# A change to a kernel

A Trainium2 kernel in raw Bass. Each change is traced through the code before it is run; then its result is given, and at the end why.

## The inputs

From the reference program:

~~~python
D_MODEL = 1024
BATCH = 1
SEQ = 256
DEPTH = 2
GRID_W = 64
CTX_LEN = 256
EPS = 1e-6
NEG_INF = -1e30
D_A = 1024
K_A = 3
N_HEADS = 8
N_KV = 2
HEAD_DIM = 128
GROUP = N_HEADS // N_KV
Q_W = N_HEADS * HEAD_DIM
KV_W = N_KV * HEAD_DIM
WINDOW = 128
BLOCK = 128
ROPE_THETA = 10000.0
D_C = 1024
K_C = 4
LRU_BLOCKS = 8
LRU_BS = D_C // LRU_BLOCKS
LRU_C = 8.0
D_D = 1024
K_D = 31
N_BRANCH = 4
D_FF = -(-8 * D_MODEL // (3 * 256)) * 256
SPLIT_SIZES = (D_A, D_A, D_A, Q_W, KV_W, KV_W, D_C, D_C, D_D, D_D, N_BRANCH * D_MODEL)
N_IN = 3 * D_A + Q_W + 2 * KV_W + 2 * D_C + 2 * D_D + N_BRANCH * D_MODEL
kernel_name = 'hybrid_parallel_dit_block'
_drawn_inputs = setup_inputs
def setup_inputs(seed: int = 0) -> dict:
    key = jax.random.key(seed)
    ks = iter(jax.random.split(key, 40))
    f32 = jnp.float32
    def nrm(shape, scale):
        return jax.random.normal(next(ks), shape, f32) * scale
    u = jax.random.uniform(next(ks), (DEPTH, 2, D_C), f32, 0.9, 0.999)
    s = u ** (1.0 / LRU_C)
    lam = jnp.log(s) - jnp.log1p(-s)
    return {
        'x': nrm((BATCH, SEQ, D_MODEL), 1.0),
        'c': nrm((BATCH, D_MODEL), 1.0),
        'ctx': nrm((BATCH, CTX_LEN, D_MODEL), 1.0),
        'c_ctx': nrm((D_MODEL,), 1.0),
        'w_mod': nrm((DEPTH, D_MODEL, 6 * D_MODEL), 0.5 * D_MODEL ** -0.5),
        'b_mod': nrm((DEPTH, 6 * D_MODEL), 0.02),
        'g_mix': 1.0 + nrm((DEPTH, D_MODEL), 0.02),
        'w_in': nrm((DEPTH, D_MODEL, N_IN), D_MODEL ** -0.5),
        'conv_a': nrm((DEPTH, K_A, D_A), K_A ** -0.5),
        'sink': nrm((DEPTH, N_HEADS), 0.5),
        'conv_c': nrm((DEPTH, K_C, D_C), K_C ** -0.5),
        'conv_c_b': nrm((DEPTH, D_C), 0.02),
        'lru_wa': nrm((DEPTH, 2, LRU_BLOCKS, LRU_BS, LRU_BS), LRU_BS ** -0.5),
        'lru_ba': nrm((DEPTH, 2, D_C), 0.02),
        'lru_wx': nrm((DEPTH, 2, LRU_BLOCKS, LRU_BS, LRU_BS), LRU_BS ** -0.5),
        'lru_bx': nrm((DEPTH, 2, D_C), 0.02),
        'lru_lam': lam,
        'conv_d': nrm((DEPTH, K_D, D_D), K_D ** -0.5),
        'conv_d_b': nrm((DEPTH, D_D), 0.02),
        'ln_d_g': 1.0 + nrm((DEPTH, D_D), 0.02),
        'ln_d_b': nrm((DEPTH, D_D), 0.02),
        'w_a_out': nrm((DEPTH, D_A, D_MODEL), D_A ** -0.5),
        'w_b_out': nrm((DEPTH, Q_W, D_MODEL), Q_W ** -0.5),
        'w_c_out': nrm((DEPTH, D_C, D_MODEL), D_C ** -0.5),
        'w_d_out': nrm((DEPTH, D_D, D_MODEL), D_D ** -0.5),
        'w_out': nrm((DEPTH, D_MODEL, D_MODEL), D_MODEL ** -0.5),
        'g_ffn': 1.0 + nrm((DEPTH, D_MODEL), 0.02),
        'w_ffn_in': nrm((DEPTH, D_MODEL, 2 * D_FF), D_MODEL ** -0.5),
        'w_ffn_out': nrm((DEPTH, D_FF, D_MODEL), D_FF ** -0.5),
        'g_final': 1.0 + nrm((D_MODEL,), 0.02),
    }
def setup_inputs(seed=0):
    import zlib
    import numpy as np
    out = dict(_drawn_inputs(seed))
    spreads = {}
    factors = {'g_mix': 3.714,
     'sink': 8.0,
     'lru_ba': 48.656,
     'lru_bx': 37.798,
     'conv_d_b': 38.489,
     'ln_d_g': 64.0,
     'ln_d_b': 64.0,
     'g_ffn': 7.502,
     'g_final': 8.419,
     'conv_c_b': 3.563}
    for name, (base, spread) in spreads.items():
        noise = np.random.default_rng([zlib.crc32(name.encode()), seed]).standard_normal(out[name].shape)
        drawn = base * np.exp(spread * noise) if base else spread * noise
        out[name] = jnp.asarray(drawn.astype(out[name].dtype))
    for name, factor in factors.items():
        out[name] = (out[name] * factor).astype(out[name].dtype)
    return out
~~~

## The kernel

This version passes the check below. Parts that the changes do not touch are left out, as marked.

~~~python
from contextlib import ExitStack
import numpy as np
import concourse.bass as bass
from concourse import mybir
P = 128
F32 = mybir.dt.float32
F32R = mybir.dt.float32r
ALU = mybir.AluOpType
ACT = mybir.ActivationFunctionType
AX = mybir.AxisListType
ds = bass.ds
DEPTH = 2
D = 1024
KC = D // P
# ... lines 15 to 28 left out
HALF = SLAB // 2
# ... lines 30 to 53 left out
            return conv_order()[first:first + shares[n]]
        first += sum(shares)
    raise KeyError(stage)
POOL_WHOLE = ("c_in", "kv", "q", "d_in", "c_out", "b_out", "a_cu", "a_b", "w_out")
WARM_UP = (2, 3)
GELU_C = 0.7978845608028654
GELU_A = 0.044715
NEG = -1e30
_cols, _at = {}, 0
for _name, _n in (("b_mod", 48), ("g_mix", 8), ("g_ffn", 8), ("conv_a", 24), ("conv_c", 32), ("conv_c_b", 8),
                  ("ba", 16), ("bx", 16), ("lam", 16), ("conv_d", 248), ("conv_d_b", 8), ("ln_g", 8), ("ln_b", 8),
                  ("g_final", 8), ("sink", 8)):
    _cols[_name] = _at
    _at += _n
NPRM = _at
STAGES = [("c_in", 8), ("kv", 2), ("q", 4), ("d_in", 8), ("c_out", 8), ("b_out", 8), ("a_cu", 8), ("a_b", 4),
          ("a_out", 8), ("d_out", 8), ("w_out", 4)]
for _f, _n in enumerate(FF_PARTS):
# ... lines 72 to 78 stand in the diff
    return 2 if w < 12 else 1
def unit_sums(w, c):
    return sum(unit_vectors(x) for x in range(w)) + c + 1
def unit_column(w, c):
    at = 0
    for lo, hi in UNIT_BATCHES:
        both = [x for x in range(lo, hi) if unit_vectors(x) == 2]
        if lo <= w < hi:
            return at + 16 * (w - lo if c == 0 else hi - lo + w - lo)
        at += 16 * (hi - lo + len(both))
    raise KeyError(w)
def batch_columns(j):
    lo, hi = UNIT_BATCHES[j]
    return unit_column(lo, 0), 16 * sum(unit_vectors(x) for x in range(lo, hi))
def pair_base(layer, stage):
    n = layer * LAYER_SLABS
    for name, k in STAGES:
        if name == stage:
# ... lines 97 to 102 left out
    def __init__(self, sem, names, base=0):
        self.sem = sem
# ... lines 105 to 108 left out
def build(nc, stream, modw, lruw, xT, cT, prm, rope, consts, outT):
    with ExitStack() as ctx:
# ... lines 111 to 119 left out
        S = sb("S", KC * NT)
# ... lines 121 to 142 left out
        PS = ctx.enter_context(nc.psum_tensor("PS", [P, 8, 512], F32))
# ... lines 144 to 148 left out
        def tmp(i, a=0, b=NT):
            return TMP[:, i * NT + a:i * NT + b]
# ... lines 151 to 190 left out
        def bank(b, w=NT, a=0):
            return PS[:, b, a:a + w]
        def seqs(ap, c):
# ... lines 194 to 220 left out
        def stage_sems(l):
# ... lines 222 to 224 left out
            def both(name, names, turns):
                a[name] = Steps(sem(name), names) if l == 0 else Steps(L[0][name].sem, names, turns * len(names.split()))
# ... lines 227 to 231 left out
            st("mod_v", f"b2 {first} m2 m3 m4 m5 a2 a3 m6 m7" if l == 0 else f"b2 {first} a2")
            for nm in ("n1", "n2"):
# ... lines 234 to 237 left out
            again("un_h", rows_of + " root")
# ... lines 239 to 270 left out
            st("di_v", "k0 m0 s0 n0 f0 k1 m1 s1 n1 f1 d0 r0 q0 d1 r1 q1 " + ("m2 s2 n2 f2 d2 r2 q2a q2" if ctx_unit else ""))
            st("di_s", " ".join(f"s{u}" for u in range(2 + ctx_unit)))
            st("di_p", " ".join(x for x, _ in ATTENTION[l] if x[0] in "to"))
            tiles = range(KC)
            st("ln_v", " ".join([f"a{k}" for k in tiles[1:]] + ["mu"] + [f"c{k}" for k in tiles] + [f"v{k}" for k in tiles[1:]]
                                + ["rstd", "n0"]
                                + [f"n{k} s{k - 1}" for k in tiles if k > 0] + [f"s{KC - 1}"]))
            st("ln_a", " ".join([f"q{k}" for k in tiles] + ["rms"] + [f"g{k}" for k in tiles]))
# ... lines 279 to 307 left out
        def seqs_of(l):
            return 2 if l == 0 else 1
        @block.sync
        def _(sp):
# ... lines 312 to 338 left out
            for l in range(DEPTH):
# ... lines 340 to 350 left out
                def loads(first, end):
                    cuts = [pair_base(l, name) + x for name, x in (("d_in", -1), ("c_out", -1), ("b_out", -1), (LAST_OUT, -1), (LAST_OUT, 1))]
                    edges = [first] + [x for x in cuts if first < x < end] + [end]
# ... lines 354 to 369 left out
                sp.wait_ge(fin_v, 1 + NX // P + (j + 1) * KC // 4)
                sp.dma_start(outT[:, part], CD[:, part]).then_inc(out_stored, 16)
            sp.wait_ge(out_stored, 64)
        @block.gpsimd
        def _(pool):
            def low(m, s, h, half=HALF):
                pool.wait_ge(hi_done[s], 2 * m + (h + 1))
                a, b = s * SLAB + h * half, s * SLAB + (h + 1) * half
                nc.gpsimd.tensor_tensor(WL[:, a:b], RAW[:, a:b], WH[:, a:b].bitcast(F32), ALU.subtract)\
                    .then_inc(lo_done[h][s], 1)
            for s in range(2):
                for h in range(2):
                    low(0, s, h)
            runs = [(0, 1, 0)]
            for l in range(DEPTH):
                for name, n in STAGES:
                    first, halves = pair_base(l, name) + 1, 0 if name == "c_in" else 2 if l == 0 or name in POOL_WHOLE else 1
                    if halves == runs[-1][2] and name != "ff_in0":
# ... lines 388 to 394 stand in the diff
                            pool.wait_ge(L[l][nm + "_a"].sem, KC + 1 + k * c_all + c + 1)
                            nh, nl = normed(nm)
# ... lines 397 to 404 stand in the diff
                    first += 1
                for l in range(DEPTH):
                    if l > 0 and first == pair_base(l, "kv") + 1:
                        norm_low(l, "n1", 2)
                end_of = end - (end - 1 in ff_first)
                cuts = [pair_base(l, LAST_OUT) + x for l in range(DEPTH) for x in (0, 2)]
                edges = [first] + [x for x in cuts if first < x < end_of] + [end_of]
                for lo, hi in zip(edges, edges[1:]):
                    with pool.Fori(lo, hi) as m:
                        for s in range(2):
                            for h in range(halves):
                                low(m, s, h, SHORT if lo in cuts[::2] else HALF)
                if end - 1 in ff_first:
# ... lines 418 to 425 stand in the diff
        @block.tensor
        def _(pe):
            def mm(out, lhs, rhs, start, stop):
                return nc.tensor.matmul(out, lhs, rhs, start=start, stop=stop)
            def begin(m, s, halves=2, free=1):
                for h in range(halves):
                    pe.wait_ge(lo_done[h][s], m + 1)
                pe.wait_ge(slab_out[s], m + free)
            def second_half(m, s):
                pe.wait_ge(lo_done[1][s], m + 1)
            def products(s, t, z, w, k, nk=KC):
                zh, zl, at = z
                out = bank(2 * s + t, w)
                a = s * SLAB + k * 2 * P + t * P
                wh, wl = WH[:, a:a + P], WL[:, a:a + P]
                mm(out, wh, row(zh, k, w, at), k == 0, False)
                mm(out, wh, row(zl, k, w, at), False, False)
                return mm(out, wl, row(zh, k, w, at), False, k == nk - 1)
            def norm_row_high(k, l, nm, c_all):
                pe.wait_ge(L[l][nm + "_a"].sem, KC + 1 + (k + 1) * c_all)
# ... lines 446 to 448 left out
            def norm_row(k, l, nm, c_all):
                pe.wait_ge(L[l][nm + "_h"].sem, norm_lows(k, c_all - 1, c_all, False))
                if norm_lows(k, c_all - 1, c_all, True):
                    pe.wait_ge(L[l][nm + "_g"].sem, norm_lows(k, c_all - 1, c_all, True))
            def slab(m, s, ops, nk=KC, before=None, ready=None, order=(0, 1), halves=2, between=None, free=1):
                begin(m, s, halves, free)
                if ready is not None:
# ... lines 456 to 469 left out
                if before is not None and ops[0][0] is not H:
# ... lines 471 to 481 left out
                for j, t in enumerate(order):
                    z, w = ops[t]
                    for k in range(nk):
                        if before is not None and z is not H:
# ... lines 486 to 490 left out
                    if j == 0 and between is not None:
                        between()
            def stage(l, name, ops, nk=KC, before=None, pairs=None, ready=None):
                b = pair_base(l, name)
                first, end = pairs or (0, dict(STAGES)[name] // 2)
# ... lines 496 to 502 left out
                if end > first:
                    with pe.Fori(first, end) as i:
# ... lines 505 to 525 left out
                last.then_inc(mod_cols, 1)
            H, Z, Z2 = (HH, HL, 0), (ZH, ZL, 0), (ZH, ZL, NX)
            FH, FZ = (ZH, ZL, 0), (HH, HL, 0)
            def unscaled_slab(m, l):
                a, vectors = L[l], range(seqs_of(l))
                uh, ul = a["un_h"], a["un_l"]
                begin(m, 0, 1)
                for k in range(KC):
                    name = f"k{k}c{vectors[-1]}"
                    pe.wait_ge(uh.sem, uh.at(0, name))
                    pe.wait_ge(ul.sem, ul.at(0, name))
                    if k == KC // 2:
                        second_half(m, 0)
                    for t in range(2):
                        wh, wl = weights_of(0, t, k)
                        for c in vectors:
                            out = ubank(t, c, NX + 2)
                            mm(out, wh, urow(HH, k, c, NX + 2), k == 0, False)
                            mm(out, wh, urow(HL, k, c, NX + 2), False, False)
# ... lines 545 to 554 stand in the diff
                for k in tiles_:
                    pe.wait_ge(L[l][nm + "_a"].sem if l < DEPTH else fin_a, k + 1)
                    last = token_sums(row(S, k, w), w, False, k == KC - 1)
                return last
            def token_sums(squares, w, start, stop):
                for c in range(w // P):
                    last = mm(bank(7, 1, c), squares[:, c * P:(c + 1) * P], ONES[:, 0:1], start and c == 0, stop and c == w // P - 1)
                return last
            def spread(scaled, w):
                for c in range(w // P):
                    pe.wait_ge(scaled, 1 + c + 1)
                    last = mm(bank(7, P, c * P), ONES, tmp(1, c * P, (c + 1) * P), True, True)
                return last
            def keep_warm(count):
                for _ in range(count):
                    mm(bank(0, 2 * P), ONES, CST[:, 0:2 * P], True, True)
            def stage_and_sums(l, name, nk, before, after, nm, w, wo):
                b = pair_base(l, name)
                for n in range(4):
                    i, s = n // 2, n % 2
                    z = Z if name == "w_out" else FZ
                    slab(i + b, s, [(z, wo), (z, wo)], nk, before if n == 0 else None, halves=1,
                         between=None)
                    if (l, name, n) == (0, "w_out", 2):
                        unit_columns(1)
                if nm == "n2":
# ... lines 581 to 631 left out
            for l in range(DEPTH):
                a = L[l]
                W = seqs_of(l) * NX
# ... lines 635 to 755 left out
                stage_and_sums(l, "w_out", KC, lambda k: pe.wait_ge(a["ws_v"].sem, k + 1), l, "n2", W, W)
                for f, nf in enumerate(FF_PARTS):
                    if f == 0:
                        b = pair_base(l, "ff_in0")
                        unscaled_slab(b, l)
                        slab(b, 1, [(FH, W), (FH, W)], ready=(l, "n2", seqs_of(l)), halves=1)
# ... lines 762 to 771 left out
        def _(act):
            def fn(out, in_, f, **kw):
                return nc.scalar.activation(out, in_, f, **kw)
            def high(m, s, halves=range(2), half=HALF):
                act.wait_ge(raw_loaded[s], 16 * m + 16)
                for h in halves:
                    x = slice(s * SLAB + h * half, s * SLAB + (h + 1) * half)
                    fn(WH[:, x], RAW[:, x], ACT.Copy).then_inc(hi_done[s], 1)
            def tiles(m, s, t=1):
                act.wait_ge(tile_done[s], 2 * m + (t + 1))
# ... lines 782 to 787 left out
            def mod_copy(q, u):
                act.wait_ge(mod_used[1], u + 1)
                fn(MROW[q % 2], bank(5 + q % 2, NX), ACT.Copy).then_inc(mod_copied, 1)
            def stage(l, name, body, some=None, rows_first=False, opening=None):
                b, pairs = pair_base(l, name), dict(STAGES)[name] // 2
                last = (l, name) == (DEPTH - 1, STAGES[-1][0])
                def one(i, s, more=True, high_first=True, half=HALF):
                    if more:
                        tiles(i + b, s)
                    if high_first and more:
                        high(i + (b + 1), s, half=half)
                    all_out(act, l, name)
                    body(2 * i + s, s, i + b)
                    if not high_first and more:
                        high(i + (b + 1), s, half=half)
                lo, hi = some or (0, pairs - last)
                hi -= rows_first
                if opening is not None:
                    opening(b)
                    one(0, 1)
                    lo = 1
                with act.Fori(lo, hi) as i:
                    for s in range(2):
                        one(i, s)
                if rows_first:
                    for s in range(2):
                        one(hi, s, high_first=s == 0, half=SHORT if b + pairs == pair_base(l, LAST_OUT) else HALF)
                if last:
                    for s in range(2):
                        one(pairs - 1, s, more=False)
            def norm_squares(l, nm, w, tiles_):
                for k in tiles_:
                    fn(row(S, k, w) if k else bank(7, w), row(X, k, w), ACT.Square)\
                        .then_inc(L[l][nm + "_a"].sem if l < DEPTH else fin_a, 1)
            def stage_and_squares(l, name, after, nm, w):
                b, end = pair_base(l, name), (l, name) == (DEPTH - 1, STAGES[-1][0])
# ... lines 824 to 837 stand in the diff
                    unscaled_high(l, range(KC - 2, KC))
            def unscaled_high(l, rows, shifts=False):
                a, vectors = L[l], range(seqs_of(l))
                if shifts:
                    act.wait_ge(a["mod_v"].sem, a["mod_v"].at(0, "a2" if l else "a3"))
                    for c in vectors:
                        fn(ushift(HH, c), shift_of(c), ACT.Copy).then_inc(a["un_h"].sem, 1)
                for k in rows:
                    for c in vectors:
                        fn(urow(HH, k, c), row(X, k, NX, c * NX), ACT.Identity, scale=AMP[:, (2 + c) * KC + k:(2 + c) * KC + k + 1])\
                            .then_inc(a["un_h"].sem, 1)
            def norm_root(l, nm, c_all):
                na, np_ = L[l][nm + "_a"].sem, L[l][nm + "_p"].sem
                act.wait_ge(np_, 1)
                fn(tmp(0, 0, c_all * NX // P), bank(7, c_all * NX // P), ACT.Sqrt, scale=1.0 / D, bias=EPSC).then_inc(na, 1)
                diagonals(L[l][nm + "_v"].sem, c_all * NX // P)
            def diagonals(inverse, m):
                act.wait_ge(inverse, 1)
                for c in range(m):
                    fn(tmp(1, c * P, (c + 1) * P), IDENT, ACT.Identity, scale=tmp(0, m + c, m + c + 1)).then_inc(inverse, 1)
            def norm_high(l, nm, shift, c_all, some=None, between=None):
                na, nv = L[l][nm + "_a"].sem, L[l][nm + "_v"].sem
                rounded = normed(nm)[0]
                for k in some or range(KC):
                    for c in range(c_all):
                        act.wait_ge(nv, 1 + (0 if some else c_all * NX // P) + k * c_all + c + 1)
                        gp = not some and on_gpsimd(k, c, c_all)
                        src = row(S, k, NX, c * NX) if some or gp else scratch(nm, k, c)
                        bias = MOD[:, c * 48 + shift + k:c * 48 + shift + k + 1]
                        ins = fn(row(rounded, k, NX, c * NX), src, ACT.Identity, bias=bias)
                        if gp:
                            ins = fn(src, src, ACT.Identity, bias=bias)
                        ins.then_inc(na, 1)
                    if k in (between or {}):
                        between[k]()
# ... lines 873 to 892 left out
            high(0, 0)
            for p in range(MOD_FIRST // 2):
                mod_copy(p, p)
                norm_high(0, "n1", 0, 2, range(2 * p, 2 * p + 2))
            for l in range(DEPTH):
                a = L[l]
                C = seqs_of(l)
                W = C * NX
                if l > 0:
                    norm_root(l, "n1", 2)
                    high(pair_base(l, "c_in"), 1)
                    norm_high(l, "n1", 0, 2)
                else:
                    high(0, 1)
# ... lines 907 to 910 left out
                def front(n):
                    s, m = n % 2, b + n // 2
                    act.wait_ge(tile_done[s], 2 * m + 1)
                    fn(padded(n, 2), seqs(bank(2 * s), 2), ACT.Copy).then_inc(fa.sem, 1)
                    tiles(m, s)
# ... lines 916 to 921 left out
                def gelu(n):
                    s = n % 2
                    act.wait_ge(fv.sem, fv.at(n, "p"))
                    fn(seqs(tmp(4, 0, W), C), padded(n, C), ACT.Tanh, scale=GELU_C * GELU_A).then_inc(fa.sem, 1)
                def decays(n):
# ... lines 927 to 929 left out
                    for j, name in enumerate(("r", "i")):
                        for d in range(2):
                            out = lru(n, 2 * d + j)
                            fn(seqs(out, 2) if d else ctx_first(out), seqs(bank(4 + 2 * d + j), 2), ACT.Tanh, scale=0.5,
# ... lines 934 to 939 left out
                def z_high(n):
                    act.wait_ge(a["ci_r"].sem, a["ci_r"].at(n, "y"))
                    fn(row(ZH, n, W), lru(n, 5, W), ACT.Copy).then_inc(a["ci_h"].sem, 1)
                for n in range(KC):
# ... lines 944 to 947 left out
                    high(m + 1, s)
# ... lines 949 to 953 left out
                def swapped(source, home):
                    for q in range(4):
                        to, at = slice(32 * q, 32 * q + 32), slice(32 * (q ^ 1), 32 * (q ^ 1) + 32)
                        last = fn(PS[to, home, 0:NT].rearrange("p (t n) -> p t n", t=2), source[at, :, 0:NX], ACT.Copy)
                    return last
                b = pair_base(l, "kv")
                tiles(b, 0)
                for t in range(2):
                    fn(KR[t], bank(t), ACT.Copy).then_inc(*((slab_out[0], 1) if t else (ks.sem, 1)))
                act.wait_ge(slab_out[1], b + 1)
                high(b + 1, 0)
# ... lines 965 to 971 left out
                tiles(b, 1)
                for t in range(2):
                    fn(row(S, 4 + t), bank(2 + t), ACT.Copy).then_inc(*((slab_out[1], 1) if t else (ks.sem, 1)))
                high(b + 1, 1)
                roots(KC - 1)
                act.wait_ge(av.sem, av.at(KC - 1, "iu1"))
                for t in range(2):
                    fn(KT[t][:, NX:NT], KR[t][:, NX:NT], ACT.Copy).then_inc(ks.sem, 1)
# ... lines 980 to 983 left out
                def q_in(n, s, m):
# ... lines 985 to 990 left out
                    if l == 0:
                        for t in range(2):
                            fn(row(CD, 2 * n + t, NC, NX), bank(2 * s + t, NC, NX), ACT.Copy).then_inc(qs, 1)
# ... lines 994 to 997 left out
                def stage_q(n, s):
                    fn(row(S, 2 + s, W), row(CD, n, W), ACT.Copy).then_inc(a["di_qs"].sem, 1)
                for n in range(3):
                    tiles(b + n // 2, n % 2)
                    q_in(n, n % 2, b + n // 2)
                    high(b + n // 2 + 1, n % 2)
# ... lines 1004 to 1020 left out
                tiles(b + 1, 1)
                high(b + 2, 1)
# ... lines 1023 to 1029 left out
                def d_in(n, s, m, more=True):
                    def turned(u):
# ... lines 1032 to 1034 left out
                        fn(PT[u % 2], bank(4 + u), ACT.Copy).then_inc(da.sem, 1)
# ... lines 1036 to 1046 left out
                    if l > 0:
                        tiles(m, s)
                        high(m + 1, s)
                    act.wait_ge(dp.sem, dp.at(n, f"o{units - 1}"))
                    act.wait_ge(a["di_qs"].sem, n + 1)
                    fn(row(CD, n, W), bank(7, W), ACT.Copy).then_inc(da.sem, 1)
                    tiles(m, s)
                    fn(padded(n, C), seqs(bank(2 * s + 1, W), C), ACT.Tanh, scale=0.5).then_inc(da.sem, 1)
                    if l == 0:
                        high(m + 1, s)
# ... lines 1057 to 1061 left out
                if l:
                    b = pair_base(l, "c_out")
                    act.wait_ge(da.sem, da.at(KC - 1, "zh"))
                    for n in range(KC):
                        s, m = n % 2, b + n // 2
                        tiles(m, s)
                        high(m + 1, s)
                        all_out(act, l, "c_out")
                        gate("co")(n, s, m)
                        fn(row(ZH, n, W, NX), row(CD, n, W), ACT.Copy).then_inc(a["bz_h"].sem, 1)
                else:
                    stage(l, "c_out", gate("co"), some=(0, 3))
                    b = pair_base(l, "c_out") + 3
                    tiles(b, 0)
                    high(b + 1, 0)
# ... lines 1077 to 1079 left out
                    for k in range(KC):
                        fn(row(ZH, k, W), row(CD, k, W), ACT.Copy).then_inc(a["bz_h"].sem, 1)
                    tiles(b, 1)
                    gate("co")(KC - 1, 1, b)
                    high(b + 1, 1)
                stage(l, "b_out", gate("bo"))
                def a_cu(n, s, m):
                    sa, sv = a["ac_a"], a["ac_v"]
                    fn(tmp(s, 0, W), bank(2 * s, W), ACT.Copy).then_inc(sa.sem, 1)
# ... lines 1089 to 1091 left out
                    fn(row(ZH, n, W), tmp(2 + s, 0, W), ACT.Copy).then_inc(sa.sem, 1)
                stage(l, "a_cu", a_cu)
                def a_b(n, s, m):
                    for t in range(2):
# ... lines 1096 to 1099 left out
                        fn(row(ZH, 2 * n + t, W), bank(6 + t, W) if l else tmp(2 * s + t, 0, W), ACT.Copy).then_inc(a["ab_a"].sem, 1)
# ... lines 1101 to 1103 left out
                for k in range(KC):
                    act.wait_ge(lv.sem, lv.at(0, f"c{k}"))
                    fn(padded(k, C), seqs(row(CD, k, W), C), ACT.Square).then_inc(la.sem, 1)
# ... lines 1107 to 1111 left out
                if l:
                    tiles(b, 0)
                    gate("ao")(4, 0, b)
                    high(b + 1, 0, range(1))
                for k in range(KC):
                    act.wait_ge(lv.sem, max(lv.at(0, f"n{k}"), lv.at(0, f"s{k - 2}") if k > 1 else 0))
                    fn(bank(5 + k % 2, W), row(CD, k, W), ACT.Sigmoid, bias=par(l, "ln_b", k)).then_inc(la.sem, 1)
                    if k == KC // 2 and l == 0:
                        tiles(b, 0)
                        high(b + 1, 0)
                    if l and k == 1:
                        high(b + 1, 0, range(1, 2))
# ... lines 1124 to 1126 left out
                tiles(b, 1)
                high(b + 1, 1)
                gate("ao")(5, 1, b)
                b = pair_base(l, "a_out") + 3
                tiles(b, 0)
                high(b + 1, 0)
                gate("ao")(KC - 2, 0, b)
                act.wait_ge(tile_done[1], 2 * b + 1)
                for k in range(KC):
                    act.wait_ge(lv.sem, lv.at(0, f"s{k}"))
                    fn(row(ZH, k, W), row(CD, k, W), ACT.Copy).then_inc(a["ln_h"].sem, 1)
                tiles(b, 1)
                gate("ao")(KC - 1, 1, b)
                high(b + 1, 1)
                stage(l, "d_out", gate("do"), some=(0, 3))
                b = pair_base(l, "d_out") + 3
                for s in range(2):
                    if s:
                        act.wait_ge(tile_done[s], 2 * b + 1)
                        for k in range(KC - 1):
                            out_of(act, l, "d_out", k)
                            fn(row(ZH, k, W), row(S, k, W), ACT.Copy).then_inc(a["ws_a"].sem, 1)
                    tiles(b, s)
                    if s:
                        gate("do")(6 + s, s, b)
                        high(b + 1, s)
                    else:
                        high(b + 1, s)
                        gate("do")(6 + s, s, b)
                out_of(act, l, "d_out", KC - 1)
# ... lines 1157 to 1171 stand in the diff
                    def ff_in(n, s, m):
                        fn(tmp(s, 0, W), bank(2 * s, W), ACT.Sigmoid).then_inc(fa.sem, 1)
                        act.wait_ge(fv.sem, fv.at(n, "z"))
# ... lines 1175 to 1182 stand in the diff
                            last = fn(tmp(0, c * NX, (c + 1) * NX), ubank(0, c), ACT.Sigmoid, bias=SM[:, c:c + 1])
                        last.then_inc(fa.sem, 1)
                        act.wait_ge(fv.sem, fv.at(0, "z"))
                        fn(row(HH, 0, W), bank(7, W), ACT.Copy).then_inc(fa.sem, 1)
                    stage(l, f"ff_in{f}", ff_in, rows_first=True, opening=unscaled_in if f == 0 else None)
                    if f < len(FF_PARTS) - 1:
                        stage(l, f"ff_out{f}", lambda n, s, m: None)
                    else:
                        if l + 1 < DEPTH:
                            decay(l + 1)
                        stage_and_squares(l, f"ff_out{f}", l + 1, "n1", W)
            act.wait_ge(fin_p, 1)
            fn(tmp(0, 0, NX // P), bank(7, NX // P), ACT.Sqrt, scale=1.0 / D, bias=EPSC).then_inc(fin_a, 1)
            diagonals(fin_v, NX // P)
        @block.vector
        def _(dve):
            V = nc.vector
            def tt(out, x, y, op):
                return V.tensor_tensor(out, x, y, op)
            def stt(out, x, sc, y, op0, op1):
                return V.scalar_tensor_tensor(out, x, sc, y, op0, op1)
            def ts(out, x, s1, s2, op0, op1=None):
                return V.tensor_scalar(out, x, s1, s2, op0, op1) if op1 is not None else V.tensor_scalar(out, x, s1, None, op0)
            MUL, ADD, SUB, MAX = ALU.mult, ALU.add, ALU.subtract, ALU.max
            def stage(l, name, body, some=None, opening=None):
                b, pairs = pair_base(l, name), dict(STAGES)[name] // 2
                last = (l, name) == (DEPTH - 1, STAGES[-1][0])
                def one(i, s, more=True, half=HALF):
                    dve.wait_ge(tile_done[s], 2 * (i + b) + 2)
                    body(2 * i + s, s, i + b)
                    if l == DEPTH - 1 and more and name not in POOL_WHOLE:
                        low(i + (b + 1), s, half)
                lo, hi = some or (0, pairs - last)
                if opening is not None:
# ... lines 1217 to 1275 left out
            def low(m, s, half=HALF):
                dve.wait_ge(hi_done[s], 2 * m + 2)
                x = slice(s * SLAB + half, s * SLAB + 2 * half)
                tt(WL[:, x], RAW[:, x], WH[:, x].bitcast(F32), SUB).then_inc(lo_done[1][s], 1)
# ... lines 1280 to 1320 left out
            for l in range(DEPTH):
                a = L[l]
                C = seqs_of(l)
                W = C * NX
                mv = a["mod_v"]
                def modulation(j, lo, n, vectors=2):
                    dve.wait_ge(mod_cols, MOD_FIRST // 2 + j + 1)
                    for c in range(vectors):
                        tt(MOD[:, c * 48 + lo:c * 48 + lo + n[c]], PS[:, 4, c * n[0]:c * n[0] + n[c]],
                           par(l, "b_mod", lo, n[c]), ADD).then_inc(mv.sem, 1)
                def amplitudes(which, g, off, after, last, vectors=2):
                    dve.wait_ge(mv.sem, mv.at(0, after))
                    for c in range(vectors):
                        stt(AMP[:, (2 * which + c) * KC:(2 * which + c + 1) * KC],
                            MOD[:, c * 48 + off:c * 48 + off + KC], 1.0, par(l, g, 0, KC), ADD, MUL).then_inc(mv.sem, 1)
                    dve.wait_ge(mv.sem, mv.at(0, last))
                ts(BD2[:, :], par(l, "conv_d_b", 0, KC), 2.0, None, MUL).then_inc(mv.sem, 1)
                def inverse_root(nm, c_all):
                    dve.wait_ge(a[nm + "_a"].sem, KC + 1)
                    m = c_all * NX // P
# ... lines 1341 to 1375 left out
                else:
                    modulation(3, 0, (48, 16))
                    amplitudes(0, "g_mix", 8, "m1", "a1")
                    amplitudes(1, "g_ffn", 32, "a1", "a2", vectors=1)
                    dve.wait_ge(pads_cleared, 2)
                def norm(nm, which, shift, c_all):
                    na, nv, nh = a[nm + "_a"].sem, a[nm + "_v"].sem, a[nm + "_h"].sem
                    rounded, rest = normed(nm)
                    def scaled(k):
                        for c in range(c_all):
                            gp = on_gpsimd(k, c, c_all)
                            if k > 1 and not gp:
                                dve.wait_ge(nh, norm_lows(k - 2, c, c_all, False))
# ... lines 1389 to 1391 left out
                    def lows(k):
                        for c in [c for c in range(c_all) if not on_gpsimd(k, c, c_all)]:
                            dve.wait_ge(na, KC + 1 + k * c_all + c + 1)
# ... lines 1395 to 1405 left out
                def conv(out, src_at, n, c, name, taps, step, first_bias=None, some=None):
                    o = seqs(out, c)
                    for k in some or range(taps):
                        src, w = src_at(k - taps // 2), par(l, name, n + 8 * k)
                        if k == 0 and first_bias is not None:
# ... lines 1411 to 1425 left out
                def front(n):
# ... lines 1427 to 1438 left out
                    stt(padded(n, C), seqs(tmp(4, 0, W), C), 1.0 / GELU_A, seqs(bank(2 * s + 1, W), C), ADD, MUL).then_inc(fv.sem, 1)
                def gelu(n):
                    s = n % 2
                    dve.wait_ge(fa.sem, fa.at(n, "th"))
                    stt(padded(n, C), seqs(tmp(4, 0, W), C), 1.0, seqs(bank(2 * s + 1, W), C), ADD, MUL).then_inc(slab_out[s], 1)
                def weights(n):
                    for d in range(2):
                        dve.wait_ge(aa.sem, aa.at(n, f"i{d}"))
                        u, i = tmp(n % 2), lru(n, 2 * d + 1)
                        stt(seqs(i, 2), seqs(i, 2), 1.0, seqs(u, 2) if d else ctx_first(u), ADD, MUL).then_inc(av.sem, 1)
# ... lines 1449 to 1468 left out
                def outputs(n):
                    dve.wait_ge(ar.sem, ar.at(n, "h1"))
                    tt(seqs(lru(n, 0, W), C), ctx_first(lru(n, 4))[:, 0:C], seqs(lru(n, 5, W), C), ADD).then_inc(ar.sem, 1)
                    dve.wait_ge(ar.sem, ar.at(n, "rec"))
                    dve.wait_ge(slab_out[n % 2], b + n // 2 + 2)
                    stt(seqs(lru(n, 5, W), C), seqs(lru(n, 0, W), C), 0.25, padded(n, C), MUL, MUL).then_inc(ar.sem, 1)
# ... lines 1475 to 1550 left out
                def maxima(n, u):
# ... lines 1552 to 1561 left out
                    else:
                        step(V.reduce_max(mx, seqs(bank(6), 2), AX.X), "m2")
# ... lines 1564 to 1588 left out
                def d_in_slab(n, s, m):
# ... lines 1590 to 1599 left out
                    stt(padded(n, C), padded(n, C), 1.0, seqs(bank(2 * s, W), C), ADD, MUL).then_inc(slab_out[s], 1)
# ... lines 1601 to 1603 left out
                def conv_d(taps):
                    sv = a["cd"].sem
                    for i, k in taps:
                        for t in range(2):
                            j = 2 * i + t
                            acc = seqs(bank(4 + i % 2, W, t * W) if l else bank(4 + 2 * (i % 2) + t, W), C)
                            w = par(l, "conv_d", j + 8 * k)
                            out = seqs(row(CD, j, W), C) if k == TAPS_D - 1 else acc
                            if k > 0:
                                dve.wait_ge(sv, 2 * conv_order().index((i, k - 1)) + t + 1)
                            if k == 0:
                                ins = ts(out, padded(j, C, -(TAPS_D // 2)), w, BD2[:, j:j + 1], MUL, ADD)
                            else:
                                ins = stt(out, padded(j, C, k - TAPS_D // 2), w, acc, MUL, ADD)
# ... lines 1618 to 1650 left out
                for n in range(KC):
# ... lines 1652 to 1657 left out
                    tt(seq[:, 0:C, PAD:PAD + NX], seqs(tmp(s, 0, W), C), seqs(bank(2 * s + 1, W), C), MUL)\
                        .then_inc(slab_out[s], 1)
                    conv_d(taps[1:2])
                    for k in range(TAPS_A):
# ... lines 1662 to 1665 left out
                        o = acc = seqs(bank(6 + s, W) if l else tmp(2 + s, 0, W), C)
                        if l and k == TAPS_A - 1:
                            o = seqs(row(S, n, W, NX), C)
                        src, w = seq[:, 0:C, PAD + k - TAPS_A // 2:PAD + k - TAPS_A // 2 + NX], par(l, "conv_a", n + 8 * k)
# ... lines 1670 to 1704 left out
                def row_sums(name, at, part):
                    for k in range(1, KC):
# ... lines 1707 to 1710 left out
                        tt(seqs(tmp(4, 0, W) if k == KC - 1 else part, C), at(0) if k == 1 else seqs(part, C), at(k), ADD)\
                            .then_inc(lv.sem, 1)
                dve.wait_ge(a["cd"].sem, KC * TAPS_D)
                row_sums("a", lambda k: seqs(row(CD, k, W), C), bank(4, W))
# ... lines 1715 to 1720 left out
                row_sums("v", lambda k: padded(k, C), bank(6, W))
# ... lines 1722 to 1732 left out
                for k in range(KC):
# ... lines 1734 to 1736 left out
                    if l and k == 3:
                        low(pair_base(l, "a_out") + 3, 0)
                ln_gate(KC - 1)
                b = pair_base(l, "a_out") + 3
                for s in range(l, 2):
                    dve.wait_ge(tile_done[s], 2 * b)
                    gated("ao")(4 + s, s, b - 1)
                    if l:
                        low(b, s)
# ... lines 1746 to 1749 left out
                if l == DEPTH - 1:
                    low(b + 1, 0)
# ... lines 1752 to 1760 left out
                if l == DEPTH - 1:
                    low(b + 1, 1)
                stage(l, "d_out", gated("do"), some=(0, 3))
                b = pair_base(l, "d_out") + 3
                for s in range(2):
# ... lines 1766 to 1771 left out
                    if l == DEPTH - 1 and s == 0:
                        low(b + 1, s)
                dve.wait_ge(a["ws_a"].sem, KC)
                z_low(KC - 1, W, row(S, KC - 1, W)).then_inc(a["ws_v"].sem, 1)
                if l == 0:
                    modulation(0, 16, (8, 8))
                    dve.wait_ge(mv.sem, mv.at(0, "m3"))
                    unit_parts("d_out", 7)
                if l == DEPTH - 1:
                    low(b + 1, 1)
                def residual(n, s, gt, t):
                    ins = []
                    for c in range(C):
                        x = row(X, 2 * n + t, NX, c * NX)
                        g = MOD[:, ds(2 * n + (t + gt + 48 * c), 1)] if not isinstance(n, int) else \
                            MOD[:, 2 * n + t + gt + 48 * c:2 * n + t + gt + 48 * c + 1]
                        ins.append(stt(x, bank(2 * s + t, NX, c * NX), g, x, MUL, ADD))
                    return ins
                def added(n, s, m):
                    residual(n, s, 40, 0)
                    residual(n, s, 40, 1)[-1].then_inc(slab_out[s], 1)
                def added_and_summed(name, gt, after, nm):
                    b, last = pair_base(l, name), (l, name) == (DEPTH - 1, STAGES[-1][0])
                    half = a[residual_of(name) + "_v"].sem
                    sq, part = (L[after][nm + "_a"].sem, L[after][nm + "_s"].sem) if after < DEPTH else (fin_a, fin_s)
                    end = KC - 1 if nm == "n2" else KC - 3
                    def summed(k):
                        dve.wait_ge(sq, k + 1)
                        if k > 1:
                            dve.wait_ge(part, k - 1)
                        tt(row(S, 0, W) if k == end else bank(7, W), bank(7, W), row(S, k, W), ADD).then_inc(part, 1)
# ... lines 1803 to 1820 stand in the diff
                        if l == 0:
                            unit_parts(name, n)
                        if l == DEPTH - 1 and name not in POOL_WHOLE and n < (2 if last else 3):
                            low(m + 1, s, SHORT if name == LAST_OUT and n < 2 else HALF)
                    for k in range(KC - 2, end + 1):
                        summed(k)
                    if nm == "n2":
                        unscaled_low(range(KC - 2, KC))
                def unscaled_low(rows, shifts=False):
                    uh, ul = a["un_h"], a["un_l"]
                    if shifts:
                        for c in range(C):
                            dve.wait_ge(uh.sem, uh.at(0, f"s{c}"))
                            tt(ushift(HL, c), shift_of(c), ushift(HH, c).bitcast(F32), SUB).then_inc(ul.sem, 1)
                    for k in rows:
                        for c in range(C):
                            dve.wait_ge(uh.sem, uh.at(0, f"k{k}c{c}"))
                            stt(urow(HL, k, c), row(X, k, NX, c * NX), AMP[:, (2 + c) * KC + k:(2 + c) * KC + k + 1],
                                urow(HH, k, c).bitcast(F32), MUL, SUB).then_inc(ul.sem, 1)
                added_and_summed("w_out", 16, l, "n2")
                inverse_root("n2", C)
                norm("n2", 1, 24, C)
                for f in range(len(FF_PARTS)):
# ... lines 1844 to 1852 left out
                    def unscaled_in():
                        ue = a["un_e"]
                        for t in range(2):
                            for c in range(C):
                                ts(SM[:, 2 * t + c:2 * t + c + 1], ubank(t, c, 1, NX), 1.0, None, MUL).then_inc(ue.sem, 1)
                        dve.wait_ge(a["un_h"].sem, a["un_h"].at(0, "root"))
                        for t in range(2):
                            for c in range(C):
                                tt(ubank(t, c), ubank(t, c), tmp(1, c * NX, (c + 1) * NX), MUL).then_inc(ue.sem, 1)
                        dve.wait_ge(ue.sem, ue.at(0, f"b1{C - 1}"))
                        dve.wait_ge(fa.sem, fa.at(0, "sg"))
                        for c in range(C):
# ... lines 1865 to 1868 left out
                        dve.wait_ge(ue.sem, ue.at(0, f"r1{C - 1}"))
                        for c in range(C):
# ... lines 1871 to 1876 left out
                    if l == 0 and f == 0:
                        modulation(2, 40, (8, 8))
# ... lines 1879 to 1894 left out
def slab_tiles(w, c0, c1=None, r0=0):
    cols = [c0, c0 + P if c1 is None else c1]
# ... lines 1897 to 1953 left out
def kernel(**inputs):
# ... lines 1955 to 1958 left out
    for l in range(DEPTH):
# ... lines 1960 to 1964 left out
        prm.append(np.concatenate(
            [columns(w[k][l]) for k in ("b_mod", "g_mix", "g_ffn", "conv_a", "conv_c", "conv_c_b", "lru_ba", "lru_bx",
# ... lines 1967 to 1982 left out
~~~

## The check

Each version is built for the chip and then run in the instruction-level simulator with its race detector on. The run must end, and the outputs must be finite and agree with the reference within bounds. A version can fail by a data race, a semaphore race, a deadlock, NaN or inf, wrong values, a read of memory that it has not written, or a refusal by the build. The simulator fills memory that was never written with NaN and refuses most reads of bytes that still belong to an earlier tile.

## Change 1, to the kernel above

~~~diff
--- before.py
+++ after.py
@@ -72,7 +72,7 @@
     STAGES += [(f"ff_in{_f}", _n), (f"ff_out{_f}", 4)]
 LAYER_SLABS = sum(n for _, n in STAGES)
 def on_gpsimd(k, c, seqs):
-    return k >= 2 and c == 1 if seqs == 2 else k >= 3 and k % 2 == 1
+    return seqs == 2 and k >= 2 and c == 1
 def norm_lows(k, c, seqs, gpsimd):
     return sum(on_gpsimd(x, y, seqs) == gpsimd for x in range(KC) for y in range(seqs) if (x, y) <= (k, c))
 def unit_vectors(w):
@@ -388,7 +388,7 @@
                         first = runs.pop()[0]
                     runs.append((first, pair_base(l, name) + 1 + n // 2, halves))
             runs[-1] = (runs[-1][0], DEPTH * LAYER_SLABS // 2, runs[-1][2])
-            def norm_low(l, nm, c_all, between=None):
+            def norm_low(l, nm, c_all):
                 for k in range(KC):
                     for c in range(c_all):
                         if on_gpsimd(k, c, c_all):
@@ -397,8 +397,6 @@
                             nc.gpsimd.tensor_tensor(row(nl, k, NX, c * NX), row(S, k, NX, c * NX),
                                                     row(nh, k, NX, c * NX).bitcast(F32), ALU.subtract)\
                                 .then_inc(L[l][nm + "_g"].sem, 1)
-                            if between is not None and k == 3:
-                                between()
             ff_first = [pair_base(l, "ff_in0") for l in range(DEPTH)]
             for first, end, halves in [r for r in runs if r[2]]:
                 if first - 1 in ff_first:
@@ -418,8 +416,8 @@
                     l = ff_first.index(end - 1)
                     for s, h in ((0, 0), (0, 1), (1, 0), (1, 1)):
                         low(end - 1, s, h)
-                    norm_low(l, "n2", seqs_of(l), (lambda: low(end, 0, 0)) if l else None)
-                    for s, h in ((0, 0), (0, 1)) if l == 0 else ((0, 1),):
+                    norm_low(l, "n2", seqs_of(l))
+                    for s, h in ((0, 0), (0, 1)):
                         low(end, s, h)
                     for h in range(2 if l == 0 else 1):
                         low(end, 1, h)
@@ -545,10 +543,10 @@
                             last = mm(out, wl, urow(HH, k, c, NX + 2), False, k == KC - 1)
                         if k == KC - 1:
                             last.then_inc(tile_done[0], 1)
-                    if k == 2:
+                    if k == 1:
                         pe.wait_ge(a["n2_s"].sem, KC - 1)
                         token_sums(row(S, 0, len(vectors) * NX), len(vectors) * NX, True, True).then_inc(a["n2_p"].sem, 1)
-                    if k == 4:
+                    if k == 3 + l:
                         spread(a["n2_v"].sem, len(vectors) * NX).then_inc(a["n2_p"].sem, 1)
             pe.wait_ge(par_loaded, 32)
             def square_sums(l, nm, w, tiles_):
@@ -824,14 +822,19 @@
                 table(ACT.Sqrt)
                 for n in range(4):
                     i, s = n // 2, n % 2
+                    if nm == "n2" and n == (2 if l else 3):
+                        unscaled_high(l, range(4 if l else KC - 2), True)
                     if n < (2 if end else 3):
                         tiles(i + b, s)
                         high(i + b + 1, s, half=SHORT if name == LAST_OUT and n < 2 else HALF)
                     first = L[l][residual_of(name) + "_v"]
-                    if nm == "n2" and n == 3:
-                        unscaled_high(l, range(KC - 2), True)
+                    if nm == "n2" and n == 3 and l:
+                        unscaled_high(l, range(4, KC - 2))
                     act.wait_ge(first.sem, first.at(n, "x0"))
                     norm_squares(after, nm, w, range(2 * n, 2 * n + 1))
+                    if nm == "n2" and n == 3:
+                        tiles(i + b, s)
+                        high(i + b + 1, s, range(1))
                     out_of(act, l, name, n)
                     norm_squares(after, nm, w, range(2 * n + 1, 2 * n + 2))
                 if nm == "n2":
@@ -1157,15 +1160,17 @@
                 fn(row(ZH, KC - 1, W), row(S, KC - 1, W), ACT.Copy).then_inc(a["ws_a"].sem, 1)
                 stage_and_squares(l, "w_out", l, "n2", W)
                 m = pair_base(l, "ff_in0")
-                high(m, 1, range(1))
                 norm_root(l, "n2", C)
                 high(m, 1, range(1, 2))
                 def next_high():
                     tiles(m, 0)
                     high(m + 1, 0, range(1))
-                norm_high(l, "n2", 24, C, between={2: next_high, 5: lambda: high(m + 1, 0, range(1, 2))} if l else None)
-                act.wait_ge(a["n2_p"].sem, 2)
-                fn(tmp(1, 0, W), bank(7, W), ACT.Copy).then_inc(a["un_h"].sem, 1)
+                def root_copy():
+                    act.wait_ge(a["n2_p"].sem, 2)
+                    fn(tmp(1, 0, W), bank(7, W), ACT.Copy).then_inc(a["un_h"].sem, 1)
+                turns = (3, 5) if l else (5, 6)
+                norm_high(l, "n2", 24, C, between={1: root_copy, turns[0]: next_high,
+                                                   turns[1]: lambda: high(m + 1, 0, range(1, 2))})
                 table(ACT.Sigmoid)
                 for f in range(len(FF_PARTS)):
                     fa, fv = a[f"fi{f}_a"], a[f"fi{f}_v"]
@@ -1175,8 +1180,6 @@
                         fn(row(HH, n, W), bank(7, W), ACT.Copy).then_inc(fa.sem, 1)
                     def unscaled_in(m):
                         tiles(m, 0)
-                        if l == 0:
-                            high(m + 1, 0)
                         for c in range(C):
                             ue = a["un_e"]
                             act.wait_ge(ue.sem, ue.at(0, f"r0{c}"))
@@ -1803,18 +1806,17 @@
                     for n in range(KC // 2):
                         s, m = n % 2, b + n // 2
                         ahead = nm == "n2" and n == 3
-                        if ahead:
-                            if l == 0:
-                                modulation(1, 24, (16, 16))
-                                amplitudes(1, "g_ffn", 32, "m5", "a3")
+                        if ahead and l == 0:
+                            modulation(1, 24, (16, 16))
+                            amplitudes(1, "g_ffn", 32, "m5", "a3")
                             unscaled_low(range(4), True)
-                        for k in range(0 if ahead else max(1, 2 * n - 2), 0 if ahead else 2 * n):
+                        for k in range(max(1, 2 * n - 2), 2 * n):
                             summed(k)
+                        if nm == "n2" and n == 2 and l:
+                            unscaled_low(range(4), True)
                         dve.wait_ge(tile_done[s], 2 * m + 1)
                         residual(n, s, gt, 0)[-1].then_inc(half, 1)
                         if ahead:
-                            for k in range(KC - 4, KC - 2):
-                                summed(k)
                             unscaled_low(range(4, KC - 2))
                         dve.wait_ge(tile_done[s], 2 * m + 2)
                         residual(n, s, gt, 1)[-1].then_inc(slab_out[s], 1)
~~~

### Trace

1. Hunks in diff order.
- H1 `on_gpsimd`: false everywhere for seqs 1; feeds `norm_lows`, `n2_h`, `n2_g`.
- H2, H3 `norm_low`: `between` dropped.
- H4 pool: `low(end,0,0)`, `low(end,0,1)` after `norm_low` in both layers; `hi_done[0]`, `lo_done`.
- H5 PE `unscaled_slab`: `token_sums` at k 1, `spread` at k 3+l; bank 7, `n2_s`, `n2_v`, `n2_p`.
- H6 ACT `stage_and_squares`: layer 1 `unscaled_high` split over n 2 and 3; new `tiles` and `high(.., range(1))` at n 3; HH, WH, RAW, `un_h`.
- H7 ACT: `root_copy` inside `norm_high` after k 1; `next_high` in both layers; `tmp(1)`, bank 7.
- H8: `high(m+1,0)` leaves `unscaled_in`.
- H9 DVE: `summed` order; layer 1 `unscaled_low(range(4), True)` at n 2.

2. H1–H4 counts. Layer 1, seqs 1: every row now goes through DVE `lows`, `norm_lows(k,0,1,False)` = k+1, and `norm_row` skips the `_g` wait since that count is 0. All sides derive from `on_gpsimd`. Scratch reuse is held by `dve.wait_ge(nh, norm_lows(k - 2, ...))` for k > 1. The pool issues `low(end,0,0)` and `low(end,0,1)` once each, before and after, each behind `hi_done[0] >= 2*end + h + 1`. Counts are unchanged.

3. `hi_done` order. Let b = `pair_base(l,"w_out")`, m = b+2 = ff_in0. At n 3, i = 1, s = 1, so `high(b+2, 1, range(1))` is the removed `high(m, 1, range(1))`. It now stands behind `tiles(b+1, 1)`, so PE has finished WH slot 1. Half 1 follows after `norm_root`. In layer 0, `high(m+1,0)` becomes two halves at k 5 and 6, the first behind `tiles(m, 0)`. Increments per slot stay two per pair, in order h0, h1.

4. `un_h` order. Layer 0: shifts, k0..5 at n 3, k6..7 after the loop, root. Layer 1: shift, k0..3 at n 2, k4..5 at n 3, k6..7, root. The name order is kept, and `norm_high` increments only `na`.

5. Does layer 1 ACT read X rows 0..3 at n 2 before DVE finishes them? Rows 0, 1 come from n 0, rows 2, 3 from n 1. ACT passed `first.at(1,"x0")` and `out_of(act, l, name, 1)` before squaring rows 2 and 3, and issues these reads afterwards. At n 3, rows 4, 5 follow `out_of(.., 2)`. X rows are next written in ff_out. The shifts wait on `mod_v` "a2", which covers `amplitudes(1, "g_ffn", 32, "a1", "a2")`. The HH writes come one trip earlier; w_out reads Z = (ZH, ZL), and H's last printed readers are the gate stages up to d_out, whose tiles ACT waited on. `urow` and `normed` are left out.

6. DVE cycles at n 2 and 3. Layer 1, n 2: `summed(2)` needs `sq >= 3`, `summed(3)` needs `sq >= 4`; ACT gives both in its n 1. `unscaled_low(range(4), True)` needs ACT's n 2 head, which needs `out_of(1)` and `mod_v` "a2". n 3: `summed(4)`, `summed(5)` need ACT's n 2 squares, which need DVE's n 2 residuals, already issued. Layer 0, n 3: `unscaled_low(range(4), True)` needs ACT's n 3 head, waiting on "a3", issued just above. ACT's new `tiles(b+1,1)` needs `tile_done[1] >= 2b+4` from PE, which has no printed wait on that ACT point. `part` still counts 1..7. This section resolves without a cycle.

7. H5 bank 7. `token_sums` waits `n2_s >= 7`, the last `summed`, which is the last DVE access of bank 7. `spread` waits `n2_v >= 1+c+1`, given by ACT `diagonals` after the Sqrt read and DVE's inverse. Does PE block early? At k 1 it needs `n2_s` 7, independent of slab m. ACT reaches `norm_root` after `unscaled_high(6..7)`. Rows k 4..7 of the slab need `un_l`, issued before `inverse_root`. `second_half` at k 4 needs pool `low(m,0,1)`, from ACT's n 2 `high`. `tile_done[0]` reaches 2m+2 without `norm_high`, so `next_high` is released.

8. `root_copy` write to `tmp(1,0,W)`. It overwrites the diagonals that `spread` reads; `act.wait_ge(a["n2_p"].sem, 2)` is the completion of the last spread matmul. The Trainium skill, "TensorE: Matmul & The Clock Gate", states that matmuls end in program order, so that wait covers all of them. Is `tmp(1)` also `scratch("n2", k, c)`? `scratch` is left out. The next printed writer of `tmp(1)`, the Sigmoid of n 1, comes later on ACT as before.

9. `root_copy` read of bank 7 against DVE. Before the change the copy stood after all of `norm_high`, whose waits on `nv` up to 1+m+KC·c_all covered every `scaled(k)`. Now it stands after k 1, behind `nv >= 1 + c_all*NX//P + c_all + c + 1` only: 5 in layer 1, 9 in layer 0. `scaled(2)` onward are unordered with it; `scaled(2)` c0 waits on `nh` row 0, which needs only ACT's k 0. Where does `scaled` take the spread root from? For "n1" no copy out of bank 7 is printed: `norm_root`, `high`, `norm_high` only. For "n2" the copy previously came after `norm_high`, so `scaled` cannot have used `tmp(1)`. The `spread` output in bank 7 is the only printed source. The body itself (lines 1389–1391) is left out.

10. Consequence of step 9. ACT reads bank 7 on all 128 partitions while DVE's `scaled(2..7)` read the same bank. The Trainium skill, "PSUM — Partial Sum Buffer", states that two engines on one bank and quadrant collide, a ScalarE read against a VectorE read included, raising an error and returning wrong data. No printed wait separates them: DVE waits on `un_h` "root" only in `unscaled_in`, after `norm`. In layer 0, rows (k ≥ 2, c 1) skip even the `nh` wait. The exposure arises first in layer 0.

11. Later writers of bank 7. DVE's "z" of ff_in0 follows `dve.wait_ge(un_h, "root")`, so the copy has finished before bank 7 is rewritten.

12. Layer 0 `slab(b,1)` with `ready=(l,"n2")` needs all norm rows; ACT's `next_high` at k 5 needs only slab 0, finished earlier in PE order. Pool `norm_low` completes before `low(end,0,0)`, which needs `next_high`. WL slot 0 is rewritten behind `hi_done`, itself behind `tiles(m,0)`. That chain holds.

13. Weighing. Counts, cycles and the WH, WL and X orders close on printed lines; the `tmp(1)` order does but for `scratch`, which is left out. The open item is the moved `root_copy`: an ACT read of bank 7 with nothing ordering it against DVE's reads of the spread root in `scaled(2..7)`. The missing order holds on every schedule, while the DVE operand is inferred from the printed producers rather than quoted, and the Trainium skill does not say whether the simulator flags a read against a read. The forecast is a PSUM bank conflict at layer 0's n2 norm, with a pass as the alternative.

Verdict before the run: it fails with a data race (chance of passing: 38 in 100).

### Result

The version failed with a data race.

~~~text
PsumBankConflict: PSUM bank conflict (core 0): DVE READ(PS) and the earlier Activation READ(PS) both use PSUM bank 7, partitions 0-31, and nothing orders them: the earlier instruction is Activation instruction #565 and engine DVE is only synchronized with Activation instructions through #562.
Prior Instruction I-11802 : ACT Activation wait:S[n2_p_0]>=2 out=[dt.float32@TMP_set+512:[[3584, 128], [1, 512]]] in=[dt.float32@PS_set+3584:[[4096, 128], [1, 512]], 0, 1, 0] func=ActivationFunctionType.Copy  update:S[un_h]++1
Current Instruction I-15719 : DVE TensorScalarPtr wait:S[n2_h_0]>=1 out=[dt.float32@PS_set+512:[[4096, 128], [1, 256]]] in=[dt.float32@X_set+1024:[[4096, 128], [1, 256]], dt.float32@AMP_set+18:[[32, 128], [1, 1]], dt.float32@PS_set+3584:[[4096, 128], [1, 256]]] op0=AluOpType.mult reverse0=False op1=AluOpType.mult reverse1=False apply_transpose=False is_tensor_scalar_addr=False is_scalar_tensor_tensor=True is_tensor_tensor_scan=False negate_second_output=False  update:S[n2_v_0]++1
~~~

## Trying a fix

Steps 9 and 10 found it: `root_copy` is Activation #565, reading bank 7, while DVE's `scaled(2)`, which waits only on `n2_h >= 1`, reads it too. DVE is synchronized through #562. The copy has to follow every `scaled(k)`; calling it after `norm_high` supplies that.

~~~diff
--- before.py
+++ after.py
@@ -1170,6 +1170,7 @@
                     fn(tmp(1, 0, W), bank(7, W), ACT.Copy).then_inc(a["un_h"].sem, 1)
                 turns = (3, 5) if l else (5, 6)
-                norm_high(l, "n2", 24, C, between={1: root_copy, turns[0]: next_high,
+                norm_high(l, "n2", 24, C, between={turns[0]: next_high,
                                                    turns[1]: lambda: high(m + 1, 0, range(1, 2))})
+                root_copy()
                 table(ACT.Sigmoid)
                 for f in range(len(FF_PARTS)):
~~~

The waits of `norm_high` on `n2_v` cover the last `scaled(k)` in both layers, so the copy's read of bank 7 follows every DVE read of it. DVE asks for `root` only in `unscaled_in`, after `norm`, so no cycle appears and the `un_h` count stays. The remaining risk is a second fault in the changed layer 1 order: scratch reuse, or the earlier HH and HL writes, which rest partly on left-out lines. Chance of passing: 83 in 100.

The patched version passed the check.

The pass confirms that bank 7 is ordered once `root_copy` follows `norm_high`; the patched version was not run on a chip. It cures the fault and gives up the copy's early place after k 1. "The copy has to follow every `scaled(k)`" is too strong: `scaled(4..7)` already waited behind the early copy. A DVE wait on `un_h` "root" before `scaled(2)` would be another place to mend, untested.

## Why change 1 failed

The deciding rule is in the Trainium skill, "PSUM — Partial Sum Buffer": two engines on one bank and quadrant collide, a ScalarE read against a VectorE read included. Before the change, the copy's place after `norm_high` protected it: the last wait there, `nv >= 1+4+14+1+1 = 21` in layer 0 and 11 in layer 1, covers every `scaled` row. On a chip, reads that overlap would raise `PSUM_COLLISION` and mostly return wrong data.

The trace in hindsight. Steps 9 and 10 decided it. Steps 9, 10 and 13 reach too far where they leave `scaled(2)` onward, or `scaled(2..7)`, unordered with the copy. `scaled(4)` c 0 waits on `nh` through row 2, `lows(2)` gives that count only after ScalarE's k 2 row, and ScalarE issues that row after the copy. So `scaled(4..7)` are ordered behind the copy, and only `scaled(2)` and `scaled(3)` can be exposed.

Step 7's "last DVE access of bank 7" holds only up to `token_sums`, since `scaled` reads the bank again. The thresholds 5 and 9 of step 9 recount correctly. Step 9 inferred the bank 7 operand of `scaled` from its producers, and the message confirms it. The message also settles step 13's doubt: the checker flags a read against a read.

Steps 5 and 8 rested on left-out `urow`, `normed` and `scratch`. The patched version passes with step 5's code kept, while step 8's early `tmp(1)` write is gone from it and remains untested. The trace named no second fault, and the patched version showed none.

To carry over. When an access to a PSUM bank is moved, list every access by another engine to that bank and quadrant, reads included, and check that waits order each of them either before or after the moved access.
